# A change to a kernel

A Trainium2 kernel in raw Bass. Each change is traced through the code before it is run; then its result is given, and at the end why.

## The inputs

From the reference program:

~~~python
D_MODEL = 1024
BATCH = 1
SEQ = 1024
DEPTH = 2
DEC_BATCH = 8
DEC_SEQ = 16
PAST_LEN = 256
CHUNK = 64
HEAD_DIM = 64
D_MIX = D_MODEL
D_CONV = D_MIX // 4
CONV_WIDTH = 3
D_ATTN = D_MIX // 2
ATTN_HEADS = D_ATTN // HEAD_DIM
KV_HEADS = 2
GQA_GROUP = ATTN_HEADS // KV_HEADS
D_KV = KV_HEADS * HEAD_DIM
WINDOW = 128
WIN_CHUNKS = WINDOW // CHUNK
ROPE_DIM = HEAD_DIM // 4
ROPE_THETA = 500000.0
D_GMLP = D_MIX // 4
GMLP_HEADS = D_GMLP // HEAD_DIM
GMLP_CHUNK = 128
D_FF = 4 * D_MODEL
D_IN_PROJ = 3 * D_CONV + D_ATTN + 2 * D_KV + 2 * D_GMLP
EPS = 1e-6
kernel_name = "hymba_style_streaming_conv_swa_gmlp"
_drawn_inputs = setup_inputs
def setup_inputs(seed: int = 0) -> dict:
    key = jax.random.key(seed)
    ks = jax.random.split(key, 20)
    f32 = jnp.float32
    def nrm(k, shape, s):
        return jax.random.normal(k, shape, f32) * s
    w_buf = min(WINDOW, PAST_LEN)
    return {
        "x_prompt": nrm(ks[0], (BATCH, SEQ, D_MODEL), 1.0),
        "x_sample": nrm(ks[1], (DEC_BATCH, DEC_SEQ, D_MODEL), 1.0),
        "cache_conv": nrm(ks[2], (DEPTH, DEC_BATCH, CONV_WIDTH - 1, D_CONV), 1.0),
        "cache_k": nrm(ks[3], (DEPTH, DEC_BATCH, w_buf, KV_HEADS, HEAD_DIM), 1.0),
        "cache_v": nrm(ks[4], (DEPTH, DEC_BATCH, w_buf, KV_HEADS, HEAD_DIM), 1.0),
        "w_norm1": 1.0 + nrm(ks[5], (DEPTH, D_MODEL), 0.02),
        "w_in": nrm(ks[6], (DEPTH, D_MODEL, D_IN_PROJ), D_MODEL ** -0.5),
        "w_conv": nrm(ks[7], (DEPTH, CONV_WIDTH, D_CONV), CONV_WIDTH ** -0.5),
        "attn_sinks": nrm(ks[8], (DEPTH, ATTN_HEADS), 1.0),
        "gmlp_ln_g": 1.0 + nrm(ks[9], (DEPTH, D_GMLP), 0.02),
        "gmlp_ln_b": nrm(ks[10], (DEPTH, D_GMLP), 0.02),
        "w_spatial": nrm(ks[11], (DEPTH, GMLP_HEADS, GMLP_CHUNK, GMLP_CHUNK), GMLP_CHUNK ** -0.5),
        "b_spatial": 1.0 + nrm(ks[12], (DEPTH, GMLP_HEADS, GMLP_CHUNK), 0.1),
        "w_group_norm": 1.0 + nrm(ks[13], (DEPTH, D_MIX), 0.02),
        "w_out": nrm(ks[14], (DEPTH, D_MIX, D_MODEL), D_MIX ** -0.5),
        "w_norm2": 1.0 + nrm(ks[15], (DEPTH, D_MODEL), 0.02),
        "w_ff1": nrm(ks[16], (DEPTH, D_MODEL, D_FF), D_MODEL ** -0.5),
        "w_ff2": nrm(ks[17], (DEPTH, D_FF, D_MODEL), D_FF ** -0.5),
        "w_norm_final": 1.0 + nrm(ks[18], (D_MODEL,), 0.02),
    }
def setup_inputs(seed=0):
    import zlib
    import numpy as np
    out = dict(_drawn_inputs(seed))
    spreads = {}
    factors = {'attn_sinks': 6.944,
     'gmlp_ln_g': 21.339,
     'gmlp_ln_b': 20.396,
     'w_group_norm': 2.885,
     'w_norm2': 2.678,
     'w_norm_final': 24.488}
    for name, (base, spread) in spreads.items():
        noise = np.random.default_rng([zlib.crc32(name.encode()), seed]).standard_normal(out[name].shape)
        drawn = base * np.exp(spread * noise) if base else spread * noise
        out[name] = __import__('jax').numpy.asarray(drawn.astype(out[name].dtype))
    for name, factor in factors.items():
        out[name] = (out[name] * factor).astype(out[name].dtype)
    return out
~~~

## The kernel

This version passes the check below. Parts that the changes do not touch are left out, as marked.

~~~python
from contextlib import ExitStack
import numpy as np
import concourse.bass as bass
from concourse import mybir
F32 = mybir.dt.float32
F32R = mybir.dt.float32r
ALU = mybir.AluOpType
ACT = mybir.ActivationFunctionType
AX_X = mybir.AxisListType.X
P = 128
D = 1024
SEQ = 1024
# ... lines 13 to 16 left out
CHUNK = 64
# ... lines 18 to 24 left out
T = (SEQ + DEC_BATCH * DEC_SEQ) // P
TS = T - 1
ROWS = T * P
KD = D // P
GROUPS = 3
# ... lines 30 to 32 left out
KEYS_S = CHUNK + DEC_SEQ
LEAD = 3
MASKED = -3.0e38
COL_CONV, COL_Q, COL_KV, COL_U, COL_END = 0, 768, 1280, 1536, 2048
LAG = (1, 4)
U_KVG, U_U, U_CONV, U_Q, U_OUT, U_FF, U_END = 0, 8, 12, 24, 32, 48, 60
# ... lines 39 to 71 left out
    def tick(self, key=None):
        if self.now["l"] == 0:
            self.n += self.by
            self.seen[key] = self.n
        return self.sem, self.by
    def at(self, key):
        n = self.plan.get(key, self.by)
        return self.sem, self.now["l"] * self.plan.get("total", self.by) + n + self.base
# ... lines 80 to 88 left out
def program(nc, io, plan):
# ... lines 90 to 93 left out
    with ExitStack() as ctx:
# ... lines 95 to 111 left out
        h_all = place("h_all", [P, 2, KD, ROWS], F32R)
# ... lines 113 to 129 left out
        S = place("S", [P, 2, HEADS * P], at=base_n)
# ... lines 131 to 140 left out
        base_h = base_u - 2 * KD * ROWS * 4
        ring_all = place("ring_all", [P, 2, KD, ROWS], F32R, at=base_h)
        b_all = place("b_all", [P, 2, KD, ROWS], at=base_h)
        z_all = place("z_all", [P, 2, KD, ROWS], F32R, at=base_h)
# ... lines 145 to 156 left out
        y_rows = [b_all[:, h, k:k + 2, 0:512] for h in range(2) for k in range(0, KD, 2)]
# ... lines 158 to 165 left out
        part = [place(f"part{p}", [P, 512], at=base_u + 2048 * p) for p in range(HALF)]
# ... lines 167 to 183 left out
        gcT = place("gcT", [P, KD])
# ... lines 185 to 206 left out
        ps = ctx.enter_context(nc.psum_tensor("ps", [P, 8, 512], F32))
# ... lines 208 to 213 left out
        def sig(name, by=1, primed=None):
            return Signal(nc, ctx, name, plan, now, by, primed)
# ... lines 216 to 243 left out
        last_landed = plain("last_landed")
        op_hi, op_lo = plain("op_hi"), plain("op_lo")
        z_hi_done, z_lo_done, z_used = plain("z_hi_done"), plain("z_lo_done"), plain("z_used")
        part_set = plain("part_set")
        t_made = plain("t_made")
        pair_done, x_added, e_added = plain("pair_done"), plain("x_added"), plain("e_added")
        layer_in = sig("layer_in", 16)
        g1_in = sig("g1_in", 16)
        g2_in = sig("g2_in", 16)
        mid_in = sig("mid_in", 16)
        diag_in = sig("diag_in", 16)
        vs_in = sig("vs_in", 16)
        conv_sent = sig("conv_sent", 16)
        outs = sig("outs", 16)
        norm_ss, norm_ms, norm_r, xn_ready = sig("norm_ss"), sig("norm_ms"), sig("norm_r"), sig("xn_ready", primed=primed)
        norm_T, norm_hi, norm_lo = sig("norm_T", primed=primed), sig("norm_hi"), sig("norm_lo")
        conv_full, a_done, z_done, yc_done = sig("conv_full"), sig("a_done"), sig("z_done"), sig("yc_done")
        cc_T, cc_done, zst_T, zst_out = sig("cc_T"), sig("cc_done"), sig("zst_T"), sig("zst_out")
        gate_in = sig("gate_in", 16)
        kvg_full, kn_raw, v_done = sig("kvg_full"), sig("kn_raw"), sig("v_done")
        k_rot, kT_full, kT_done = sig("k_rot"), sig("kT_full"), sig("kT_done")
        prep_T, ws_done, kc_done, ws_zero = sig("prep_T"), sig("ws_done"), sig("kc_done"), sig("ws_zero")
        vg_done, mv_done, ve_done, rln_done = sig("vg_done"), sig("mv_done"), sig("ve_done"), sig("rln_done")
        vn_ready, mixed_full, mixed_out = sig("vn_ready"), sig("mixed_full"), sig("mixed_out")
# ... lines 268 to 273 stand in the diff
        mix_hi, mix_lo = sig("mix_hi"), sig("mix_lo", primed=primed)
        ssm_full, sg_done, rg_done = sig("ssm_full"), sig("sg_done"), sig("rg_done")
        out_full, out_acc = sig("out_full"), sig("out_acc")
        dve_step = plain("dve_step")
        next_ss, next_ms, next_r = plain("next_ss"), plain("next_ms"), plain("next_r")
        fin_in, fin_y = plain("fin_in"), plain("fin_y")
        fin_out = plain("fin_out")
        block = ctx.enter_context(nc.Block())
        def tile(t):
            return slice(t * P, (t + 1) * P)
        def sides_of(n, t):
            return [(n, t, 0), (n, t, 2)]
        def attn_of(n, t):
            return [(n, t, 1)]
        def out_table():
            order = [key for t in range(7) for key in sides_of(0, t)] + attn_of(0, 0) + sides_of(0, 7)
            order += attn_of(0, 1) + sides_of(0, TS) + [key for t in range(2, T) for key in attn_of(0, t)]
            order += [key for t in range(LEAD) for key in sides_of(1, t)]
            for t in range(T):
                order += attn_of(1, t) + (sides_of(1, t + LEAD) if t + LEAD < T else [])
            banks = [0, 2] * 3 + [3, 4, 0, 2] * T
            banks = banks[:3 * T] + [1, 0, 2, 3] * T
            table, last = {}, {}
            for key, bank in zip(order, banks):
# ... lines 298 to 369 left out
        def gain_of(i):
            if not U_OUT <= i < U_OUT + 16:
                return None
            part, j = (i - U_OUT) // 4 % 2, (i - U_OUT) % 4
            k = 2 + j if part else (0, 1, 6, 7)[j]
# ... lines 375 to 382 left out
        def _(sp):
# ... lines 384 to 409 left out
            def cols_unit(n, shift, ks, k0, c0):
                s = n % RAW
                dst = raw[:, s, :].rearrange("p (k e) -> p k e", k=4)
                unit(n, shift, dst, ks[bass.ds(k0, 4), :, bass.ds(c0, P)].rearrange("k p e -> p k e"))
            def w1_units(n, shift, f0):
                for c in range(2):
                    for hk in range(2):
                        cols_unit(n + 2 * c + hk, shift, ff1_k, now["l"] * KD + 4 * hk, f0 + c * P)
            def store_ops(b, ks):
                for k in ks:
# ... lines 420 to 425 left out
            def store_raw(b):
                parts = row_parts(b)
                sp.wait_ge(q_done, now["l"] * CHUNKS + 2 * b + 2)
                for k, name in enumerate(ROW_RAW):
                    sp.dma_start(ff_raw[now["l"], k, b], parts[name]).then_inc(raw_sent[b % 2], 16)
# ... lines 431 to 458 left out
            def f_units(b):
# ... lines 460 to 463 left out
                for j in range(4):
                    c, hk = divmod(j, 2)
                    k0, c0 = now["l"] * KD + 4 * hk, (2 * b + c) * P
# ... lines 467 to 472 left out
            def bring_x(part):
                tiles = (slice(0, HALF), slice(HALF, T))[part]
                sp.dma_start(x[:, tiles, :], x_kept[now["l"], tiles].rearrange("t p d -> p t d")).then_inc(
                    x_back[part], 16)
# ... lines 477 to 480 left out
            for l in range(DEPTH):
                now["l"] = l
                for k in range(KD):
# ... lines 484 to 504 left out
                for c in range(2):
                    for hk in range(2):
                        cols_unit(U_U + 2 * c + hk, 0, in_k, l * KD + 4 * hk, COL_U + c * P)
                for cb in range(6):
                    if cb == 0:
# ... lines 510 to 512 left out
                        for b in range(DEC_BATCH):
                            load(kc[64 * (b % 2):64 * (b % 2) + 64, b // 2, :],
                                 cache_k[l, b, CHUNK:2 * CHUNK].rearrange("r h d -> r (h d)"), mid_in, "last")
                    col = COL_CONV + (cb % 3) * 256 + (cb // 3) * P
                    for hk in range(2):
                        cols_unit(U_CONV + 2 * cb + hk, 0, in_k, l * KD + 4 * hk, col)
                for k in range(KD):
                    rows_unit(U_Q + k, 0, in_rows, l * D + k * P, COL_Q, 512)
                sp.wait_ge(*mixed_full.at(TS))
                sp.nop(nofuse=True)
                load(vs[0:64], cache_v[l, :, CHUNK:2 * CHUNK].rearrange("b r h d -> r b (h d)"),
# ... lines 524 to 526 left out
                for n in range(2):
                    for part in range(2):
                        for j in range(4):
                            i = U_OUT + 8 * n + 4 * part + j
                            cols = slice(n * 512, n * 512 + 512)
                            s = i % RAW
                            if part == 1:
# ... lines 534 to 604 left out
            for k, t in enumerate(final_order(DEPTH)):
# ... lines 606 to 704 left out
        def _(act):
# ... lines 706 to 743 left out
            def norm_high(w, t):
                for h, bank in enumerate(norm_banks(w, t)):
# ... lines 746 to 782 left out
            def rows_high(b, ks):
                l = now["l"]
                parts = row_parts(b)
                for k in ks:
# ... lines 787 to 790 left out
                    nc.scalar.activation(row_op[:, o % 3, 0, :], parts[name], ACT.Copy).then_inc(row_hi, 1)
# ... lines 792 to 811 left out
            def z_high(grp, js):
                act.wait_ge(b_in["b12"], 16 * (now["l"] * FGROUPS + grp + 1))
                act.wait_ge(z_used, 2 * (now["l"] * FGROUPS + grp) + js[0] // 2)
                for j in js:
                    nc.scalar.activation(zh[j % 2], b12[:, j, :].rearrange("p (a n) -> p a n", a=KD),
# ... lines 817 to 854 left out
            def copy_part(n, p):
# ... lines 856 to 863 left out
                nc.scalar.activation(part[p][:], ps[:, pair_bank(n, p), :], ACT.Copy).then_inc(part_set, 1)
# ... lines 865 to 900 left out
            for l in range(DEPTH):
# ... lines 902 to 940 left out
                nc.scalar.activation(kcT[:], ps[:, 3, :], ACT.Copy).then_inc(*kc_done.tick())
                def conv_a(c):
# ... lines 943 to 945 left out
                    for g in range(GROUPS):
                        act.wait_ge(*(conv_full.at((3 * c, g)) if g < GROUPS - 1 else released(U_CONV + 6 * c + 1)))
                        if c == 1:
                            act.wait_ge(*yc_done.at((0, GROUPS - 1)))
# ... lines 950 to 961 left out
                split(range(U_Q, U_Q + 2))
                conv_a(1)
                split(range(U_Q + 2, U_Q + 6))
                conv_state(1)
                split(range(U_Q + 6, U_Q + 8))
                def copy_q(t):
                    act.wait_ge(*(q_full.at(t) if t < TS else released(U_Q + 7)))
# ... lines 969 to 973 left out
                def copy_qT(t):
                    act.wait_ge(*qT_full.at(t))
                    if t >= 1:
                        act.wait_ge(*sc_full.at(t - 1))
                    src = ps[:, 2, :]
                    if t < TS:
                        nc.scalar.activation(qT[:], src, ACT.Copy).then_inc(*qT_done.tick(t))
                    else:
                        sv = src.rearrange("p (h b q) -> p b h q", h=G4, b=DEC_BATCH)
                        dv = qT[:].rearrange("p (b h q) -> p b h q", b=DEC_BATCH, h=G4)
                        nc.scalar.activation(dv, sv, ACT.Copy).then_inc(*qT_done.tick(t))
# ... lines 985 to 995 left out
                def mixed_high(t):
                    act.wait_ge(*pv_full.at(t))
                    if t >= 1:
                        act.wait_ge(*mix_lo.at(t - 1))
                        act.wait_ge(*sq_done.at(t - 1))
                    nc.scalar.activation(yat[:], ps[:, 7, :].rearrange("p (h n) -> p h n", h=G4),
                                         ACT.Copy).then_inc(*yat_done.tick(t))
                    nc.scalar.activation(hTh[:, 0:2, tile(t)], yc[:, :, tile(t)], ACT.Copy)
                    act.wait_ge(*yat_done.at(t))
                    nc.scalar.activation(hTh[:, 2:6, tile(t)], yat[:], ACT.Copy)
                    nc.scalar.activation(hTh[:, 6:8, tile(t)], ygT[:, :, tile(t)], ACT.Copy).then_inc(*mix_hi.tick(t))
                def squares_of(t):
                    if t >= 1:
                        act.wait_ge(*ssm_full.at(t - 1))
                    nc.scalar.activation(sq6[:, 0:2, :], yc[:, :, tile(t)], ACT.Square)
                    nc.scalar.activation(sqg[:], ygT[:, :, tile(t)], ACT.Square)
                    nc.scalar.activation(sq6[:, 2:6, :], yat[:], ACT.Square).then_inc(*sq_done.tick(t))
                def turned_back(t):
                    act.wait_ge(*pT_full.at(t))
                    if t >= 1:
                        act.wait_ge(*pv_full.at(t - 1))
                    n = P if t < TS else KEYS_S
                    nc.scalar.activation(pT[0:n, 0:512], ps[0:n, 5, :], ACT.Copy)
                    nc.scalar.activation(pT[0:n, 512:1024], ps[0:n, 6, :], ACT.Copy).then_inc(*pT_done.tick(t))
                for i in range(T):
                    if i == TS:
                        split(range(U_OUT, U_OUT + 2))
# ... lines 1023 to 1036 stand in the diff
                        turned_back(i - 2)
                split(range(U_OUT + 4, U_OUT + 8))
                exponentials(TS)
                for t in (TS - 2, TS - 1):
                    mixed_high(t)
                    squares_of(t)
                    turned_back(t + 1)
                mixed_high(TS)
                squares_of(TS)
                split(range(U_OUT + 8, U_OUT + 16))
                for t in range(T + 2):
                    if t >= 2:
                        norm_high(2, t - 2)
                    if t < T:
                        norm_sum(t)
                    if t in (TS - 2, TS - 1):
                        split([U_FF + t - TS + 2])
                    if t in (TS, T):
                        split([U_FF + t - TS + 2])
                split(range(ids_of_w1(1), ids_of_w1(1) + 4))
                relu_sq(0)
                for which in (0, 1):
                    for pair in range(2):
                        s_high(which, pair)
# ... lines 1061 to 1143 left out
        def _(dve):
            steps = [0]
            def link(ins):
                steps[0] += 1
                ins.then_inc(dve_step, 1)
                dve.wait_ge(dve_step, steps[0])
# ... lines 1150 to 1170 left out
            def norm_low(w, t):
                for h, bank in enumerate(norm_banks(w, t)):
# ... lines 1173 to 1177 left out
            def rotate(src, heads, t, done):
# ... lines 1179 to 1184 left out
                link(V.tensor_tensor(rtB[:, 0:heads, 8:16], v[:, :, 0:8], s1, ALU.mult))
# ... lines 1186 to 1206 left out
                        last = V.tensor_tensor(zs[:, :, 2:], bank[:, n:GW].rearrange("p (b q) -> p b q", b=DEC_BATCH),
                                               aT[:, SEQ:].rearrange("p (b q) -> p b q", b=DEC_BATCH), ALU.mult)
                    last.then_inc(*z_done.tick((c, g)))
            def conv_taps(c):
                dve.wait_ge(*z_done.at((c, GROUPS - 1)))
                dve.wait_ge(*layer_in.at("last"))
                for zv, yv in ((lambda j: zT[:, j:j + SEQ], aT[:, 0:SEQ]),
                               (lambda j: zs[:, :, j:j + DEC_SEQ],
                                aT[:, SEQ:].rearrange("p (b q) -> p b q", b=DEC_BATCH))):
                    link(V.tensor_scalar(yv, zv(0), wcT[:, c, 0:1], None, ALU.mult))
                    for j in (1, 2):
                        link(V.scalar_tensor_tensor(yv, zv(j), wcT[:, c, j:j + 1], yv, ALU.mult, ALU.add))
            def conv_gate(c):
                for g in range(GROUPS):
                    cb = 3 * c + 2
                    dve.wait_ge(*(conv_full.at((cb, g)) if g < GROUPS - 1 else released(U_CONV + 2 * cb + 1)))
                    V.tensor_tensor(yc[:, c, g * GW:(g + 1) * GW], ps[:, (0, 4)[cb % 2] + g, 0:GW],
                                    aT[:, g * GW:(g + 1) * GW], ALU.mult).then_inc(*yc_done.tick((c, g)))
            def scores_view(t):
                w = P if t < TS else KEYS_S
                return ps[:, 3:5, 0:4 * w].rearrange("p b (h n) -> p b h n", h=4), w
            def s_view(t, w):
                return S[:, t % 2, 0:8 * w].rearrange("p (b h n) -> p b h n", b=2, h=4)
            def by_head(v, w):
                return v.rearrange("p (b h) -> p b h", b=2).unsqueeze(3).broadcast_to([P, 2, 4, w])
# ... lines 1232 to 1239 stand in the diff
                V.tensor_scalar(nmx[:], mx[:], -SC, None, ALU.mult)
                V.tensor_tensor(sd[:], sink[:, kind, :], mx[:], ALU.subtract).then_inc(*mx_done.tick(t))
            def softmax_norm(t):
                w = P if t < TS else KEYS_S
                dve.wait_ge(*exp_done.at(t))
                link(V.tensor_tensor(den[:], den[:], es[:], ALU.add))
                link(V.reciprocal(den[:], den[:]))
                V.tensor_tensor(s_view(t, w), s_view(t, w), by_head(den[:], w), ALU.mult).then_inc(*p_ready.tick(t))
            def value_rows(t):
                if t >= 1:
                    dve.wait_ge(*pv_full.at(t - 1))
                if t < TS:
                    V.tensor_copy(vmix[0:64, :], v_sb[0:64, t, :])
                    if t == 0:
                        ins = V.memset(vmix[64:128, :], 0.0)
                    else:
                        ins = V.tensor_copy(vmix[64:128, :], v_sb[64:128, t - 1, :])
                    ins.then_inc(*vmix_set.tick(t))
            def mixed_low(t):
                dve.wait_ge(*mix_hi.at(t))
                for k0, k1, src in ((0, 2, yc[:, :, tile(t)]), (2, 6, yat[:]),
                                    (6, 8, ygT[:, :, tile(t)])):
                    last = V.tensor_tensor(hTl[:, k0:k1, tile(t)], src, hTh[:, k0:k1, tile(t)].bitcast(F32),
                                           ALU.subtract)
                last.then_inc(*mix_lo.tick(t))
            def square_sums(t):
# ... lines 1266 to 1268 left out
                link(V.tensor_tensor(sq6[:, 2:4, :], sq6[:, 2:4, :], sq6[:, 4:6, :], ALU.add))
# ... lines 1270 to 1282 left out
            def add_sides(n, t):
                add_rows(n, t, 0)
                add_rows(n, t, 2)
# ... lines 1286 to 1316 left out
            def rows_low(b, ks):
                parts = row_parts(b)
                for k in ks:
                    o = row_number(b, k)
                    dve.wait_ge(row_hi, row_count(b, k))
                    V.tensor_tensor(row_op[:, o % 3, 1, :], parts[ROW_OPS[k]], row_op[:, o % 3, 0, :].bitcast(F32),
# ... lines 1323 to 1358 left out
            def s_make(which, pair):
                def rows(half, depth, part):
                    k = 4 * depth + 2 * pair
                    return h_all[:, part, k:k + 2, half * HR:(half + 1) * HR].bitcast(F32)
                out = s_full[which][:, 2 * pair:2 * pair + 2, :]
                if which == 0:
                    link(V.tensor_tensor(out, rows(1, 0, 0), rows(1, 1, 0), ALU.add))
                    link(V.tensor_tensor(out, out, rows(1, 0, 1), ALU.add))
                    ins = V.tensor_tensor(out, out, rows(1, 1, 1), ALU.add)
                elif which == 1:
# ... lines 1369 to 1371 left out
                    link(V.tensor_tensor(out, first, rows(0, 0, 0), ALU.subtract))
                    ins = V.tensor_tensor(out, out, rows(0, 0, 1), ALU.subtract)
                elif which == 2:
                    link(V.tensor_tensor(out, rows(0, 0, 0), rows(1, 0, 0), ALU.subtract))
                    link(V.tensor_tensor(out, out, rows(0, 0, 1), ALU.add))
                    ins = V.tensor_tensor(out, out, rows(1, 0, 1), ALU.subtract)
                else:
# ... lines 1379 to 1381 left out
                    link(V.tensor_tensor(out, rows(0, 1, 0), second[:, 0], ALU.subtract))
                    link(V.tensor_tensor(out, out, second[:, 1], ALU.subtract))
# ... lines 1384 to 1451 left out
            def z_low(grp, j):
                dve.wait_ge(z_hi_done, (now["l"] * FGROUPS + grp) * HALF + j + 1)
                V.tensor_tensor(zl[j % 2], b12[:, j, :].rearrange("p (a n) -> p a n", a=KD), zh[j % 2].bitcast(F32),
                                ALU.subtract).then_inc(z_lo_done, 1)
            def add_pair(n, p):
# ... lines 1457 to 1466 left out
                if kind == "P1":
                    dve.wait_ge(part_set, (now["l"] * FGROUPS + grp) * HALF + p + 1)
                    ins = V.tensor_tensor(left, part[p][:], left, ALU.add)
# ... lines 1470 to 1474 left out
                elif kind == "P6":
                    link(V.tensor_tensor(part[p][:], bank, part[p][:], ALU.add))
                    ins = V.tensor_tensor(right, part[p][:], right, ALU.add)
                elif kind == "P3":
                    ins = V.tensor_tensor(right, bank, right, ALU.add)
                elif kind == "P7":
                    link(V.tensor_tensor(part[p][:], bank, part[p][:], ALU.add))
                    rows = x[:, HALF + p, :].rearrange("p (n d) -> p n d", n=2)
                    ins = V.tensor_tensor(rows, part[p][:].unsqueeze(1).broadcast_to([P, 2, 512]), rows, ALU.add)
# ... lines 1484 to 1495 left out
            for l in range(DEPTH):
                now["l"] = l
                def gate_moments(t):
                    dve.wait_ge(*vg_done.at(t))
                    link(V.bn_stats(bst[:], vn[:, t % 3, :]))
# ... lines 1501 to 1503 left out
                def gate_norm(t):
# ... lines 1505 to 1508 left out
                    link(V.scalar_tensor_tensor(row, row, mv[:, t % 2, 0:1], lng[:], ALU.subtract, ALU.mult))
# ... lines 1510 to 1561 left out
                        rotate(kn[:, i % 2, :], 2, i, k_rot)
                        gate_moments(i)
                split(range(U_CONV, U_CONV + 4))
                gate_norm(TS)
                mix_out(TS - 2)
                u_gate(0, 0)
                mix_out(TS - 1)
                u_gate(0, 1)
                mix_out(TS)
                u_gate(0, 2)
                split(range(U_CONV + 4, U_CONV + 6))
                for g in range(GROUPS):
                    u_gate(1, g)
                split(range(U_CONV + 6, U_CONV + 8))
                conv_z(0)
                split(range(U_CONV + 8, U_CONV + 10))
                conv_taps(0)
                split(range(U_CONV + 10, U_CONV + 12))
                conv_gate(0)
                split(range(U_Q, U_Q + 4))
                conv_z(1)
                split(range(U_Q + 4, U_Q + 6))
                conv_taps(1)
                conv_gate(1)
# ... lines 1586 to 1591 stand in the diff
                    V.tensor_scalar(sg[:, t, 1:2], ps[:, 1, 1:2], 1.0 / 512, EPS, ALU.mult, ALU.add)
                    V.tensor_scalar(sg[:, t, 2:3], ps[:, 1, 2:3], 1.0 / 256, EPS, ALU.mult,
                                    ALU.add).then_inc(*sg_done.tick(t))
# ... lines 1595 to 1617 stand in the diff
                add_sides(0, 1)
                value_rows(TS - 1)
                softmax_norm(TS)
                mixed_low(TS - 2)
                add_sides(0, 2)
                group_scale(TS - 3)
                square_sums(TS - 2)
                add_sides(0, 3)
                split(range(U_OUT + 4, U_OUT + 8))
                group_scale(TS - 2)
                mixed_low(TS - 1)
                add_sides(0, 4)
                square_sums(TS - 1)
                add_sides(0, 5)
                mixed_low(TS)
                group_scale(TS - 1)
                add_sides(0, 6)
                add_attn(0, 0)
                square_sums(TS)
                add_sides(0, 7)
                group_scale(TS)
                add_attn(0, 1)
                add_sides(0, TS)
                for t in range(2, T):
# ... lines 1642 to 1644 left out
                for t in range(LEAD):
                    add_sides(1, t)
                    if t < 2:
                        split(range(U_OUT + 12 + 2 * t, U_OUT + 14 + 2 * t))
                for t in range(T + 2):
                    if t < T:
                        add_attn(1, t)
                    if t + LEAD < T:
                        add_sides(1, t + LEAD)
# ... lines 1654 to 1796 left out
        def _(pe):
# ... lines 1798 to 1803 left out
            def rows_by_cols(out, t, first_id, ks, cols=512, sum_of=None, at=None):
                sum_of = sum_of or ks
                for n, k in enumerate(ks):
                    i = first_id + (k if at is None else at + n)
                    if t == 0:
                        unit_ready(i)
                    s = i % 8
                    ins = product(out, hTh[:, k, tile(t)], hTl[:, k, tile(t)], wh[:, s, 0:cols], wl[:, s, 0:cols],
                                  k == sum_of[0], k == sum_of[-1])
                    if t == TS:
                        ins.then_inc(w_used.sem, 1)
                return ins
            def cols_by_rows(out, g, first_id, ks=range(KD)):
                for k in ks:
# ... lines 1818 to 1821 left out
                    ins = product(out, wh[:, i % 8, w0:w0 + P], wl[:, i % 8, w0:w0 + P],
                                  hTh[:, k, g * GW:(g + 1) * GW], hTl[:, k, g * GW:(g + 1) * GW],
                                  k == 0, k == KD - 1)
# ... lines 1825 to 1827 left out
            def norm_turn(w, t):
# ... lines 1829 to 1831 left out
                for k in range(KD):
# ... lines 1833 to 1835 left out
            def conv_cols(cb, g):
                if cb >= 2:
                    c, kind = divmod(cb - 2, 3)
                    pe.wait_ge(*(a_done, z_done, yc_done)[kind].at((c, g)))
# ... lines 1840 to 1868 left out
                    pe.wait_ge(*ws_zero.at(None))
                else:
                    pe.wait_ge(*mixed_out.at(t - 1))
                if t == TS:
                    pe.wait_ge(*diag_in.at("last"))
                pe.wait_ge(*vn_ready.at(t))
                for g in range(4):
                    rows, c = slice(64 * (g % 2), 64 * (g % 2) + 64), g // 2
                    ins = pe.matmul(ps[rows, 7, c * P:(c + 1) * P], vn[:, t % 3, g * HD:(g + 1) * HD], w[:, g, :],
                                    start=True, stop=True)
                ins.then_inc(*mixed_full.tick(t))
            def q_turn(t):
                pe.wait_ge(*q_rot.at(t))
                if t >= 1:
                    pe.wait_ge(*qT_done.at(t - 1))
                else:
                    pe.wait_ge(*z_done.at((1, 2)))
                for h in range(G4):
                    ins = pe.transpose(ps[:, 2, h * P:(h + 1) * P], qn[:, h * P:(h + 1) * P], ident[:])
                ins.then_inc(*qT_full.tick(t))
            def scores(t):
                pe.wait_ge(*qT_done.at(t))
                if t >= 1:
                    pe.wait_ge(*exp_done.at(t - 1))
# ... lines 1893 to 1898 stand in the diff
                    if t == TS:
                        break
                    c0 = h * P
                    sides = [(ps[:, 3 + g, :], slice(64 * g, 64 * g + 64)) for g in range(2)]
                    for bank, rows in sides:
                        pe.matmul(bank[0:64, c0:c0 + 64], qT[rows, c0:c0 + 64], kT[rows, k0:k0 + 64], start=True,
                                  stop=True)
                    for bank, rows in sides:
                        ins = pe.matmul(bank[64:128, c0:c0 + P], qT[rows, c0 + 64:c0 + P], kT[rows, k0:k0 + P],
                                        start=True, stop=True)
                    if t > 0:
                        for bank, rows in sides:
                            ins = pe.matmul(bank[0:64, c0 + 64:c0 + P], qT[rows, c0:c0 + 64], kT[rows, k0 - 64:k0],
                                            start=True, stop=True)
                if t == TS:
                    for b in range(DEC_BATCH):
                        bank = ps[:, 3 + b // 4, (b % 4) * KEYS_S:(b % 4 + 1) * KEYS_S]
                        for g in range(2):
                            rows = slice(64 * g, 64 * g + 64)
                            qb = qT[rows, b * 64:(b + 1) * 64]
                            pe.matmul(bank[rows, 0:64], qb, kcT[rows, b * 64:(b + 1) * 64], start=True, stop=True)
                            ins = pe.matmul(bank[rows, 64:80], qb, kT[rows, k0 + 16 * b:k0 + 16 * b + 16],
                                            start=True, stop=True)
                ins.then_inc(*sc_full.tick(t))
# ... lines 1923 to 1931 left out
            def values(t):
# ... lines 1933 to 1941 left out
                if t < TS:
                    for g in range(2):
                        rows = slice(64 * g, 64 * g + 64)
                        for half, vv in enumerate((vmix[:, rows], v_sb[:, t, rows])):
# ... lines 1946 to 1952 left out
                            ins = pe.matmul(out[rows, :, 16 * b:16 * b + 16], vs[0:KEYS_S, b, rows],
                                            pT[0:KEYS_S, b * P + 64 * g:b * P + 64 * g + 64], start=True, stop=True)
                ins.then_inc(*pv_full.tick(t))
            def group_sums(t):
                pe.wait_ge(*sq_sum.at(t))
                if t >= 1:
                    pe.wait_ge(*sg_done.at(t - 1))
                for rows in (slice(0, 64), slice(64, P)):
                    pe.matmul(ps[rows, 1, 0:1], sq6[:, 0, rows], ones[:, 0:1], start=True, stop=True)
                for rows in (slice(0, 64), slice(64, P)):
                    pe.matmul(ps[rows, 1, 1:2], sq6[:, 2, rows], ones[:, 0:1], start=True, stop=True)
                for rows in (slice(0, 64), slice(64, P)):
                    ins = pe.matmul(ps[rows, 1, 2:3], sqg[:, 0, rows], ones[:, 0:1], start=True, stop=True)
                ins.then_inc(*ssm_full.tick(t))
            def out_bank(n, t, grp):
                bank, before, ready = OUT[n, t, grp]
                if before is not None:
                    pe.wait_ge(*out_acc.at(before))
                elif bank == 0:
                    pe.wait_ge(*qn_raw.at(TS))
                elif bank == 2:
                    pe.wait_ge(*qT_done.at(TS))
                elif bank == 1:
                    pe.wait_ge(*sg_done.at(TS))
# ... lines 1977 to 1986 stand in the diff
            def attn_rows(n, t):
                ins = rows_by_cols(out_bank(n, t, 1), t, U_OUT + 8 * n + 4, (2, 3, 4, 5), at=0)
                if t < TS:
                    ins.then_inc(*out_full.tick((n, t, 1)))
            def ff1(b, groups=range(GROUPS), chunks=(0, 1)):
                l = now["l"]
                for cc in chunks:
                    c = 2 * b + cc
                    for g in groups:
                        if c >= 2:
                            pe.wait_ge(*relu_done.count(l * 2 * CB * GROUPS + h_count(c - 2, g)))
                        ins = cols_by_rows(ps[:, 3 * cc + g, 0:GW], g, ids_of_w1(b) + 2 * cc)
                        if g < GROUPS - 1:
                            ins.then_inc(h1_full, 1)
            def ff1_by_depth(b):
                l, i0 = now["l"], ids_of_w1(b)
                for k in range(KD):
                    for cc in range(2):
                        i = i0 + 2 * cc + k // 4
                        w0 = (k % 4) * P
                        if k % 4 == 0:
                            unit_ready(i)
                        for g in range(GROUPS):
                            if k == 0:
                                pe.wait_ge(*relu_done.count(l * 2 * CB * GROUPS + h_count(2 * b + cc - 2, g)))
                            cols = slice(g * GW, (g + 1) * GW)
                            ins = product(ps[:, 3 * cc + g, 0:GW], wh[:, i % 8, w0:w0 + P], wl[:, i % 8, w0:w0 + P],
                                          hTh[:, k, cols], hTl[:, k, cols], k == 0, k == KD - 1)
                            if k == KD - 1 and g < GROUPS - 1:
# ... lines 2016 to 2045 left out
            def z_rows(grp, js):
# ... lines 2047 to 2049 left out
                for j in js:
                    pe.wait_ge(z_lo_done, (now["l"] * FGROUPS + grp) * HALF + j + 1)
                    ins = product(ps[:, 3, :].rearrange("p (a n) -> p a n", a=KD), last_in[:, j, 0, 0, :],
# ... lines 2053 to 2102 left out
            for l in range(DEPTH):
# ... lines 2104 to 2109 left out
                for t in range(T + LAG[l]):
# ... lines 2111 to 2126 left out
                    if i >= 0:
# ... lines 2128 to 2130 left out
                        ins = rows_by_cols(ps[:, 4 + i % 2, :], i, U_KVG, list(range(KD)))
# ... lines 2132 to 2144 left out
                    spatial_mix(TS - 2 + g)
                for g in range(GROUPS):
                    u_cols(1, g)
                for cb in range(6):
                    for g in range(GROUPS):
                        conv_cols(cb, g)
                        if cb == 1 and g == 0:
                            pe.wait_ge(*mid_in.at("last"))
                            pe.wait_ge(*mixed_out.at(TS))
                            pe.nop(nofuse=True)
                            for c in range(2):
                                ins = pe.transpose(ps[:, 7, 16 * c:16 * c + 16], ccin[0:16, c * P:(c + 1) * P],
                                                   ident[0:16, 0:16])
                            ins.then_inc(*cc_T.tick())
                            for b in range(4):
                                ins = pe.transpose(ps[:, 3, b * P:(b + 1) * P], kc[:, b, :], ident[:])
                            ins.then_inc(*prep_T.tick("kc"))
                        if cb == 5 and g == 0:
                            pe.wait_ge(*z_done.at((1, 0)))
                            rows_by_cols(ps[:, 0, :], 0, U_Q, range(0, 4), sum_of=range(KD))
                    if cb == 2:
                        conv_state(0)
                conv_state(1)
                rows_by_cols(ps[:, 0, :], 0, U_Q, range(4, 6), sum_of=range(KD))
# ... lines 2169 to 2181 stand in the diff
                    if i >= 3:
                        values(i - 3)
                    if i >= 2:
# ... lines 2185 to 2192 stand in the diff
                p_turn(TS - 1)
                group_sums(TS - 3)
                side_rows(0, 2)
                side_rows(0, 3)
                values(TS - 1)
                p_turn(TS)
                group_sums(TS - 2)
                side_rows(0, 4)
                side_rows(0, 5)
                values(TS)
                side_rows(0, 6)
                group_sums(TS - 1)
                attn_rows(0, 0)
                side_rows(0, 7)
                group_sums(TS)
                attn_rows(0, 1)
                side_rows(0, TS)
                for t in range(2, T):
                    attn_rows(0, t)
                for t in range(LEAD):
                    side_rows(1, t)
                for t in range(T + 2):
                    if t < T:
                        attn_rows(1, t)
                    if t + LEAD < T:
                        side_rows(1, t + LEAD)
# ... lines 2219 to 2255 left out
def kernel(**inputs):
# ... lines 2257 to 2261 left out
    for _ in range(2):
# ... lines 2263 to 2266 left out
        args += [nc.dram_tensor(f"out_{i}", shape, F32, kind="ExternalOutput").ap() for i, shape in enumerate(_OUTS)]
# ... lines 2268 to 2272 left out
~~~

## The check

Each version is built for the chip and then run in the instruction-level simulator with its race detector on. The run must end, and the outputs must be finite and agree with the reference within bounds. A version can fail by a data race, a semaphore race, a deadlock, NaN or inf, wrong values, a read of memory that it has not written, or a refusal by the build. The simulator fills memory that was never written with NaN and refuses most reads of bytes that still belong to an earlier tile. The race detector takes semaphore waits and drains, with what follows from them, as order. Queue order serves between TensorE's matmuls and transposes, except in the row-tile case below; on another engine it does not order a compute instruction's write after an earlier compute instruction's read, whatever the distance. It also counts as data races, when nothing orders them, two engines on one PSUM bank and 32-partition quadrant, reads included; two matmuls from different row tiles of one tiling mode into one bank and quadrant; and two Pool instructions in which different Q7 cores both read or both write the same 16 partitions, the cores being counted from each operand's start partition. A wait on an engine's compute instruction covers its earlier compute instructions. Most reads of SBUF or PSUM bytes last written under another tensor's name are refused, padding included.

## Change 1, to the kernel above

~~~diff
--- before.py
+++ after.py
@@ -268,6 +268,7 @@
         u_full, u_raw, ygT_done = sig("u_full"), sig("u_raw"), sig("ygT_done")
         q_full, qn_raw, q_rot, qT_full, qT_done = (sig("q_full"), sig("qn_raw"), sig("q_rot"), sig("qT_full"),
                                                    sig("qT_done"))
+        masked = sig("masked")
         sc_full, mx_done, exp_done, p_ready = sig("sc_full"), sig("mx_done"), sig("exp_done"), sig("p_ready")
         pT_full, pT_done, vmix_set = sig("pT_full"), sig("pT_done"), sig("vmix_set")
         pv_full, yat_done, sq_done, sq_sum = sig("pv_full"), sig("yat_done"), sig("sq_done"), sig("sq_sum")
@@ -1023,14 +1024,13 @@
                     copy_q(i)
                     if i == TS:
                         split(range(U_OUT + 2, U_OUT + 4))
-                    if i >= 3:
+                    if 3 <= i < TS:
                         mixed_high(i - 3)
-                    if i == TS:
-                        copy_qT(TS)
                     if i >= 1:
                         exponentials(i - 1)
-                    if i < TS:
-                        copy_qT(i)
+                    copy_qT(i)
+                    if i == TS:
+                        mixed_high(i - 3)
                     if i >= 3:
                         squares_of(i - 3)
                     if i >= 2:
@@ -1232,8 +1232,6 @@
             def softmax_max(t):
                 v, w = scores_view(t)
                 dve.wait_ge(*sc_full.at(t))
-                if t == 0:
-                    link(V.memset(ps[0:64, 3:5, :].rearrange("p b (h n) -> p (b h) n", h=4)[:, :, CHUNK:P], MASKED))
                 kind = 0 if t < TS else 1
                 link(V.tensor_reduce(mx[:].rearrange("p (b h) -> p b h", b=2), v, AX_X, ALU.max))
                 link(V.tensor_tensor(mx[:], mx[:], sink[:, kind, :], ALU.max))
@@ -1586,6 +1584,10 @@
                 split(range(U_Q + 6, U_Q + 8))
                 V.tensor_scalar(sink[:, 1, :], ones[:], sink1[:, 0:1], 8.0, ALU.mult, ALU.mult)
                 link(V.tensor_scalar(sink[:, 0, :], sink[:, 0, :], 8.0, None, ALU.mult))
+                dve.wait_ge(*kc_done.at(None))
+                dve.wait_ge(*yc_done.at((1, GROUPS - 1)))
+                V.memset(ps[0:64, 3:5, :].rearrange("p b (h n) -> p (b h) n", h=4)[:, :, CHUNK:P],
+                         MASKED).then_inc(*masked.tick())
                 def group_scale(t):
                     dve.wait_ge(*ssm_full.at(t))
                     V.tensor_scalar(sg[:, t, 0:1], ps[:, 1, 0:1], 1.0 / 256, EPS, ALU.mult, ALU.add)
@@ -1595,23 +1597,27 @@
                 for i in range(T):
                     if i == TS:
                         split(range(U_OUT, U_OUT + 2))
+                    if i == TS:
+                        softmax_max(i - 1)
                     dve.wait_ge(*qn_raw.at(i))
                     rotate(qn[:], HEADS, i, q_rot)
-                    if i >= 1:
+                    if 1 <= i < TS:
                         softmax_max(i - 1)
                     if i == TS:
                         split(range(U_OUT + 2, U_OUT + 4))
                     if i >= 2:
                         value_rows(i - 2)
+                    if i == TS:
+                        softmax_norm(i - 1)
+                        add_sides(0, 0)
                     if i >= 3:
                         mixed_low(i - 3)
-                    if i >= 1:
+                    if 1 <= i < TS:
                         softmax_norm(i - 1)
                     if i >= 4 and i < TS:
                         group_scale(i - 4)
                     if i >= 3 and i < TS:
                         square_sums(i - 3)
-                add_sides(0, 0)
                 softmax_max(TS)
                 group_scale(TS - 4)
                 square_sums(TS - 3)
@@ -1893,6 +1899,7 @@
                 else:
                     pe.wait_ge(*kc_done.at(None))
                     pe.wait_ge(*yc_done.at((1, 2)))
+                    pe.wait_ge(*masked.at(None))
                 pe.nop(nofuse=True)
                 k0 = t * P
                 for h in range(G4):
@@ -1977,10 +1984,11 @@
                 else:
                     pe.wait_ge(*exp_done.at(TS))
                 return ps[:, bank, :]
-            def side_rows(n, t):
+            def side_rows(n, t, parts=(0, 1)):
                 if n == 0:
                     pe.wait_ge(*mix_lo.at(t))
-                for part, (grp, ks) in enumerate(((0, (0, 1)), (2, (6, 7)))):
+                for part in parts:
+                    grp, ks = ((0, (0, 1)), (2, (6, 7)))[part]
                     ins = rows_by_cols(out_bank(n, t, grp), t, U_OUT + 8 * n, ks, at=2 * part)
                     if t < TS:
                         ins.then_inc(*out_full.tick((n, t, grp)))
@@ -2169,13 +2177,17 @@
                 pe.wait_ge(*z_done.at((1, 1)))
                 rows_by_cols(ps[:, 1, :], 1, U_Q, range(0, 4), sum_of=range(KD))
                 rows_by_cols(ps[:, 0, :], 0, U_Q, range(6, KD), sum_of=range(KD)).then_inc(*q_full.tick(0))
-                for i in range(T):
-                    if i >= 1:
+                rows_by_cols(ps[:, 1, :], 1, U_Q, range(4, 7), sum_of=range(KD))
+                q_turn(0)
+                rows_by_cols(ps[:, 1, :], 1, U_Q, range(7, KD), sum_of=range(KD)).then_inc(*q_full.tick(1))
+                scores(0)
+                rows_by_cols(ps[:, 0, :], 2, U_Q, range(0, 2), sum_of=range(KD))
+                for i in range(2, T):
+                    if i >= 2:
                         q_turn(i - 1)
-                        if i >= 2:
+                        if i >= 3:
                             pe.wait_ge(*qn_raw.at(i - 1))
-                        ins = rows_by_cols(ps[:, 1 if i == 1 else 0, :], i, U_Q,
-                                           list(range(KD) if i >= 2 else range(KD // 2, KD)), sum_of=range(KD))
+                        ins = rows_by_cols(ps[:, 0, :], i, U_Q, range(2 if i == 2 else 0, KD), sum_of=range(KD))
                         if i < TS:
                             ins.then_inc(*q_full.tick(i))
                         scores(i - 1)
@@ -2185,8 +2197,9 @@
                         p_turn(i - 2)
                     if i >= 4:
                         group_sums(i - 4)
+                side_rows(0, 0, parts=(0,))
                 q_turn(TS)
-                side_rows(0, 0)
+                side_rows(0, 0, parts=(1,))
                 scores(TS)
                 side_rows(0, 1)
                 values(TS - 2)
~~~

### Trace

1. Hunks, in order.
 - `masked = sig("masked")`: one new semaphore.
 - ScalarE loop: at i = 8 the order becomes `exponentials(7)`, `copy_qT(8)`, `mixed_high(5)`. Among others it touches `S`, `qT`, `yat`, `hTh` and banks 2, 3, 4 and 7.
 - `softmax_max`: the memset of banks 3 and 4 and its `link` go.
 - VectorE: that memset now stands before the query loop, after waits on `kc_done` and `yc_done`, and ticks `masked`.
 - VectorE trip i = 8: `softmax_max(7)` goes before `rotate`; `softmax_norm(7)` and `add_sides(0, 0)` go before `mixed_low(5)`.
 - `scores(0)` waits for `masked`.
 - `side_rows` takes `parts`.
 - TensorE: tile 1's K range is split 4..6 and 7 around `q_turn(0)`; tile 2's k = 0, 1 are issued after `scores(0)`; the loop starts at 2.
 - TensorE tail: `side_rows(0, 0)` is split around `q_turn(TS)`.

2. Sizes: T = (1024 + 128)/128 = 9, TS = 8, KD = 8. `masked.tick()` and `masked.at(None)` share key None, one increment per layer, so the wait is for 1 and then 2. The layer 1 increment follows all of layer 0's scores through VectorE's own waits, so no other increment can meet the first wait. How many semaphores the left-out lines hold is not printed; the growth is one.

3. Does the early mask survive `scores(0)`? The memset covers `ps[0:64, 3:5]`, per head columns 64..127. `scores(0)` writes `bank[0:64, c0:c0 + 64]` and `bank[64:128, c0:c0 + P]`; the block writing `bank[0:64, c0 + 64:c0 + P]` runs only `if t > 0`. The masked columns are therefore not written at t = 0. The matmuls use `start=True` on the same bank and quadrants. The Trainium skill's PSUM page says that this clears written-bits over the bank, not data, and VectorE reads data without regard to the bits. The MASKED values stay.

4. Is the memset ordered against earlier users of banks 3 and 4? Bank 3: TensorE transposes `kc`, ScalarE copies to `kcT` and ticks `kc_done`, VectorE waits for it. Bank 4: `conv_cols(5, 0)` writes (0, 4)[1] + 0 = 4, `conv_gate(1)` reads, and VectorE waits for `yc_done.at((1, GROUPS - 1))`, which covers its earlier reads. cb = 3 also uses bank 4, and `conv_cols(5, g)` already waits for `z_done((0, g))`... 

5. Correction to that last clause: for cb = 5, `divmod(3, 3)` is (1, 0), so the wait is `a_done.at((1, g))`, the ScalarE reader of cb = 3. That is the right one for bank 4. The body of `conv_state`, with its bank, is left out. On ScalarE `conv_state(1)` precedes `split(range(U_Q + 6, U_Q + 8))`, and VectorE's split of the same units precedes the memset. VectorE's split body is left out too; nothing printed shows a conflict there.

6. Order after the memset: VectorE ticks `masked`, TensorE waits in `scores(0)`, ticks `sc_full(0)`, and `softmax_max(0)` waits for that. The reduce therefore sees the memset without the removed `link`. No PSUM collision: scores start after the memset ends. The memset needs nothing from TensorE past the conv columns, `conv_state(1)` and the `kc` turns, so no cycle arises. The operand is the same fp32 PSUM view on VectorE as before.

7. TensorE front. Tile 1 in bank 1: k 0..3, 4..6, 7, with start at k = 0 and stop at k = 7 because `sum_of=range(KD)`. `q_turn(0)` writes bank 2 between, and `scores(0)` banks 3 and 4; bank 1's bits are untouched. `q_full.tick(1)` follows k = 7. Units 28..31 were made ready by tile 0's `range(4, 6)` and `range(6, KD)`.

8. Is bank 0 free for tile 2's k = 0, 1, with no `qn_raw` wait printed there and the one at i = 2 gone? Bank 0's last content is tile 0. `copy_q(0)` reads it and ticks `qn_raw`, VectorE waits `qn_raw.at(0)` before `rotate(..., 0, q_rot)`, and `q_turn(0)` waits for `q_rot.at(0)`. That stands before the new matmuls on TensorE, so the read is over. Tile 1's read is in bank 1 and does not matter to bank 0. At i = 2 the rest is k 2..7, then `q_full.tick(2)`. At i = 3 the wait `qn_raw.at(2)` is present. At i = 8 all eight k run, so `w_used` still gets eight increments and `released(U_Q + 7)` holds.

9. Bank 1's next writer is `group_sums(0)` at i = 4, after the wait on `qn_raw(2)` at i = 3; ScalarE's `copy_q(1)` is earlier on its queue, so this holds. Skipping i = 0 and 1 loses nothing: `p_turn`, `values` and `group_sums` start at i = 2, 3 and 4.

10. First trips for deadlock: TensorE at i = 2 needs `q_rot(1)` in `q_turn(1)`; VectorE gives it after `qn_raw(1)`, which needs `q_full(1)`, already issued. `scores(1)` needs `qT_done(1)` and `exp_done(0)`: ScalarE runs `exponentials(0)` then `copy_qT(1)`, needing `mx_done(0)` from VectorE after `rotate(1)`. It runs.

11. Trip i = 8. TensorE: `q_turn(7)`, rows of tile 8, `scores(7)` (needs `qT_done(7)`, `exp_done(6)`, both from trip 7), `values(5)`, `p_turn(6)`, `group_sums(4)` (needs `sq_sum(4)` and `sg_done(3)`, both VectorE trip 7). None needs `mixed_high(5)` or `mixed_low(5)`.
 Then part 0 of `side_rows(0, 0)`: the table's first two banks are 0 and 2. Bank 0 waits `qn_raw(8)`, bank 2 waits `qT_done(8)`. Part 0 uses units 32, 33, split at the top of trip 8; part 1 uses 34, 35, split on VectorE before `add_sides(0, 0)`.

12. Can VectorE stall in `add_sides(0, 0)` ahead of `mixed_low(5)`? It needs part 1, hence `copy_qT(8)`, hence `exponentials(7)` and `qT_full(8)`. `exponentials(7)` needs `mx_done(7)`, given by `softmax_max(7)` earlier on VectorE; `q_turn(8)` needs `q_rot(8)`, also earlier. ScalarE's `copy_qT(8)` is not behind `mix_lo(5)`: `mixed_high(6)`, which waits for `mix_lo(5)`, comes after the loop. `softmax_norm(7)` needs `exp_done(7)` only. No cycle. ScalarE then reaches `mixed_high(5)`, whose `mix_lo(4)`, `sq_done(4)` and `pv_full(5)` exist, and `mixed_low(5)` follows.

13. Overwrites in trip 8. `softmax_max(7)` rewrites `mx`, `nmx` and `sd` without the earlier `qn_raw(8)` wait before it; `sc_full(7)` follows `exp_done(6)`, which covers ScalarE's reads of tile 6 and, through `mx_done(6)`, VectorE's own. `copy_qT(8)` still waits for `sc_full(7)` before replacing `qT`. `softmax_max(8)` waits for `sc_full(8)`, after `exp_done(7)`. Tick orders of `out_full`, `out_acc`, `mix_lo` and `mx_done` keep their tile sequence.

14. The scale that `add_rows` may read for tile 0 lies in left-out lines; `group_scale(0)` runs at i = 4, and no printed producer moved behind the new place of `add_sides(0, 0)`.

15. Weighing: no fault stands. The riskiest new access is tile 2's early matmul into bank 0, closed by `pe.wait_ge(*q_rot.at(t))` in `q_turn(0)`; next the early mask, closed by `pe.wait_ge(*masked.at(None))` and the `if t > 0` block. The residue is the unseen bodies of `conv_state` and `add_rows`. The forecast is a pass.

Verdict before the run: it passes the check (chance of passing: 88 in 100).

### Result

The version passed the check. It also gave the right result on a Trainium2 chip.

## Why change 1 passed

A near version failed with a data race:

~~~text
PsumBankConflict: PSUM bank conflict (core 0): DVE WRITE(ps) and the earlier PE WRITE(ps) both use PSUM bank 3, partitions 0-31, and nothing orders them: the earlier instruction is PE instruction #990 and engine DVE is only synchronized with PE instructions through #977.
Prior Instruction I-13099 :  PE Matmult out=[dt.float32@ps_set+1920:[[4096, 64], [1, 64]]] in=[dt.float32@kT_60_set:[[1152, 64], [1, 64]], dt.float32@qT_66_set+384:[[512, 64], [1, 64]]] start_tensor_calc=True stop_tensor_calc=True tile_size=(64, 64) tile_position=(0, 0) 
[cut]
~~~

From that version to this one:

~~~diff
--- before.py
+++ after.py
@@ -269,4 +269,5 @@
         q_full, qn_raw, q_rot, qT_full, qT_done = (sig("q_full"), sig("qn_raw"), sig("q_rot"), sig("qT_full"),
                                                    sig("qT_done"))
+        masked = sig("masked")
         sc_full, mx_done, exp_done, p_ready = sig("sc_full"), sig("mx_done"), sig("exp_done"), sig("p_ready")
         pT_full, pT_done, vmix_set = sig("pT_full"), sig("pT_done"), sig("vmix_set")
@@ -1231,8 +1232,4 @@
             def softmax_max(t):
                 v, w = scores_view(t)
-                if t == 0:
-                    dve.wait_ge(*kc_done.at(None))
-                    dve.wait_ge(*yc_done.at((1, GROUPS - 1)))
-                    link(V.memset(ps[0:64, 3:5, :].rearrange("p b (h n) -> p (b h) n", h=4)[:, :, CHUNK:P], MASKED))
                 dve.wait_ge(*sc_full.at(t))
                 kind = 0 if t < TS else 1
@@ -1588,4 +1585,8 @@
                 V.tensor_scalar(sink[:, 1, :], ones[:], sink1[:, 0:1], 8.0, ALU.mult, ALU.mult)
                 link(V.tensor_scalar(sink[:, 0, :], sink[:, 0, :], 8.0, None, ALU.mult))
+                dve.wait_ge(*kc_done.at(None))
+                dve.wait_ge(*yc_done.at((1, GROUPS - 1)))
+                V.memset(ps[0:64, 3:5, :].rearrange("p b (h n) -> p (b h) n", h=4)[:, :, CHUNK:P],
+                         MASKED).then_inc(*masked.tick())
                 def group_scale(t):
                     dve.wait_ge(*ssm_full.at(t))
@@ -1899,4 +1900,5 @@
                     pe.wait_ge(*kc_done.at(None))
                     pe.wait_ge(*yc_done.at((1, 2)))
+                    pe.wait_ge(*masked.at(None))
                 pe.nop(nofuse=True)
                 k0 = t * P
~~~

The riskiest edit moves the mask for tile 0 ahead of the scores. The memset writes partitions 0-63 of banks 3 and 4, columns 64..127 of each head. `scores(0)` writes columns 0..63 of those partitions, so no bytes overlap, but bank and quadrants do. The Trainium skill's PSUM page calls that a collision of two engines even at disjoint columns; the check counts it as a race.

The near version shows it. There the memset stood in `softmax_max`, ahead of `dve.wait_ge(*sc_full.at(t))`, behind the `kc_done` and `yc_done` waits and, from trip 1, `qn_raw.at(1)`. `scores(0)` waits for the first two also, and `q_full.tick(1)`, on which `qn_raw(1)` rests, comes before `scores(0)` on TensorE, so none of the three orders the memset against those matmuls. The message's matmul writes at 1920 = 3 × 512 + 384: bank 3, head 3, first 64 columns, with `kT` at offset 0, so tile 0. The DVE write is not named in full; it is likely that memset.

Here the memset ticks `masked`, and `pe.wait_ge(*masked.at(None))` stands before the first score matmul. `sc_full(0)` then brings VectorE back for the reduce. The two old waits still order the memset after the `kc` turns and the conv banks. In the kernel before the change, the memset stood after the `sc_full` wait, which protected it. The mask survives because the block writing `bank[0:64, c0 + 64:c0 + P]` needs `t > 0`.

The trace in hindsight. The forecast was right. Step 6 decided it, with steps 3 and 4: memset, `masked`, scores, `sc_full`, reduce. Step 4's "already waits for `z_done((0, g))`" is false; step 5 corrects it to `a_done.at((1, g))`, since cb = 5 gives divmod(3, 3) = (1, 0). Step 15 ranks tile 2's early matmul into bank 0 above the mask; the near run shows the mask ordering failing, while no run shown tests bank 0 without its `q_rot` wait. Steps 5 and 14 rested on left-out bodies, `conv_state`, the splits and `add_rows`, and step 2 left the semaphore count open; the simulator pass settles these for this version in the check, and the chip gave the right result separately.

To carry over. When a PSUM memset moves ahead of the wait for the matmuls that share its bank and quadrants, check that a wait (here on the memset's own increment) or a drain, with what follows from it, orders those matmuls after the memset, even where the columns are disjoint: waits common to both engines leave the two unordered.
